# A change to a kernel

A Trainium2 kernel in Tile for eight cores. Each change is traced through the code before it is run; then its result is given, and at the end why.

## The inputs

From the reference program:

~~~python
D_MODEL = 2048
BATCH = 1
SEQ = 256
DEPTH = 1
N_HEADS = 16
HEAD_DIM = 128
D_LIN = N_HEADS * HEAD_DIM
CONV_QKV = 4
CHUNK = 64
POOL_WINDOWS = (2, 4, 8, 16)
N_POOL_GROUPS = len(POOL_WINDOWS)
D_POOL = D_MODEL
POOL_GROUP_DIM = D_POOL // N_POOL_GROUPS
D_FF = 5632
CONV_FFN = 3
EPS = 1e-6
D_IN_PROJ = 4 * D_LIN + 2 * N_HEADS + D_POOL + 2 * D_MODEL
kernel_name = "hybrid_gdn_pool_convglu_trunk"
_drawn_inputs = setup_float32
def setup_float32(seed: int = 0) -> dict:
    key = jax.random.key(0)
    ks = jax.random.split(key, 20)
    f32 = jnp.float32
    def nrm(k, shape, scale):
        return jax.random.normal(k, shape, f32) * scale
    def gain(k, shape):
        return 1.0 + 0.02 * jax.random.normal(k, shape, f32)
    x = jax.random.normal(ks[0], (BATCH, SEQ, D_MODEL), f32)
    a_init = jax.random.uniform(ks[4], (DEPTH, N_HEADS), f32, 1.0, 16.0)
    dt = jnp.exp(jax.random.uniform(ks[5], (DEPTH, N_HEADS), f32, np.log(1e-3), np.log(1e-1)))
    dt_bias = dt + jnp.log(-jnp.expm1(-dt))
    return {
        "x": x,
        "norm_mix_w": gain(ks[1], (DEPTH, D_MODEL)),
        "w_in": nrm(ks[2], (DEPTH, D_MODEL, D_IN_PROJ), D_MODEL ** -0.5),
        "conv_qkv_w": nrm(ks[3], (DEPTH, CONV_QKV, 3 * D_LIN), CONV_QKV ** -0.5),
        "a_log": jnp.log(a_init),
        "dt_bias": dt_bias,
        "gdn_norm_w": gain(ks[6], (DEPTH, HEAD_DIM)),
        "pool_w": nrm(ks[7], (DEPTH, N_POOL_GROUPS, POOL_GROUP_DIM, POOL_GROUP_DIM), POOL_GROUP_DIM ** -0.5),
        "pool_scale": gain(ks[8], (DEPTH, D_POOL)),
        "w_out": nrm(ks[9], (DEPTH, D_MODEL, D_MODEL), D_MODEL ** -0.5),
        "norm_ffn_w": gain(ks[10], (DEPTH, D_MODEL)),
        "w_up": nrm(ks[11], (DEPTH, D_MODEL, 2 * D_FF), D_MODEL ** -0.5),
        "conv_ffn_w": nrm(ks[12], (DEPTH, CONV_FFN, D_FF), CONV_FFN ** -0.5),
        "conv_ffn_b": nrm(ks[13], (DEPTH, D_FF), 0.02),
        "w_down": nrm(ks[14], (DEPTH, D_FF, D_MODEL), D_FF ** -0.5),
        "norm_final_w": gain(ks[15], (D_MODEL,)),
    }
def setup_float32(seed=0):
    import zlib
    import numpy as np
    out = dict(_drawn_inputs(seed))
    spreads = {}
    factors = {'norm_mix_w': 3.73,
     'gdn_norm_w': 26.761,
     'pool_scale': 22.147,
     'norm_ffn_w': 15.191,
     'conv_ffn_b': 21.378,
     'norm_final_w': 7.545}
    for name, (base, spread) in spreads.items():
        noise = np.random.default_rng([zlib.crc32(name.encode()), seed]).standard_normal(out[name].shape)
        drawn = base * np.exp(spread * noise) if base else spread * noise
        out[name] = __import__('jax').numpy.asarray(drawn.astype(out[name].dtype))
    for name, factor in factors.items():
        out[name] = (out[name] * factor).astype(out[name].dtype)
    return out
def setup_inputs():
    return {k: jnp.asarray(v).astype(jnp.bfloat16) for k, v in setup_float32(0).items()}
~~~

## The kernel

This version passes the check below. Parts that the changes do not touch are left out, as marked.

~~~python
import numpy as np
import ml_dtypes
import concourse.bass as bass
from concourse import mybir
AL = mybir.AluOpType
AF = mybir.ActivationFunctionType
BF = mybir.dt.bfloat16
F32 = mybir.dt.float32
I32 = mybir.dt.int32
EPS = 1e-6
G8 = [list(range(8))]
AX8 = ("core_a", "core_b", "hbm")
# ... lines 13 to 32 left out
    triu = (i[:, None] <= i[None, :]).astype(np.float32)
    lev = np.full((128, 128), 99.0, np.float32)
    for li, s in enumerate(NL):
        lev[negmask(s).T != 0] = li
    cb = lev.astype(ml_dtypes.bfloat16)
    pm = np.zeros((8, 128, 386), np.float32)
# ... lines 39 to 48 left out
def kernel(tc, ins, outs):
    nc = tc.nc
    V, S, P, T, SY = nc.vector, nc.scalar, nc.gpsimd, nc.tensor, nc.sync
# ... lines 52 to 62 left out
    ):
        def pj(shape, dt=F32, name="pj"):
            return pp.tile(shape, dt, name=name, tag="pj", bufs=3)
        def ch(shape, dt=F32, name="ch"):
            return pp.tile(shape, dt, name=name, tag="ch", bufs=3)
        def gd(shape, dt=F32, name="gd"):
            return pp.tile(shape, dt, name=name, tag="gd", bufs=2)
        xt = [sb.tile([128, 2048], BF, name=f"xt{b}", tag="b4", bufs=7) for b in range(2)]
        idt = sb.tile([128, 384], BF, name="idt")
        ident, triu, ones = idt[:, 0:128], idt[:, 128:256], idt[:, 256:384]
        triuE = idt[:, 128:384]
        nwr = sb.tile([16, 128], BF, name="nwr")
        rows = sb.tile([5, 128], BF, name="rows")
        adt = sb.tile([128, 4], BF, name="adt")
        cwr = sb.tile([4, 3, 256], BF, name="cwr", tag="rw")
        SY.dma_start(out=idt[:], in_=id_d[:, :])
        S.dma_start(out=nwr[:], in_=ins["norm_mix_w"][0].rearrange("(k p) -> k p", p=128))
# ... lines 80 to 89 left out
        pid_p = P.partition_id()
        pid_v = V.partition_id()
# ... lines 92 to 99 left out
        arE = arena("arE", 8192, "E")
        arK = arena("arK", 3976, "K")
        nmt = arK[:, 3080:3976].rearrange("p (l c) -> p l c", l=7)
# ... lines 103 to 109 left out
        def wseg(t, slot, off, pieces=4):
# ... lines 111 to 113 left out
        wk = wseg(arA, 0, pid * 256 + 2048)
        SY.dma_start(out=cwr[:], in_=ins["conv_qkv_w"][0].rearrange("t (s r) -> t s r", s=3)[:, :, bass.ds(pid * 256, 256)])
        wba = view(arK, 0, 32)
# ... lines 117 to 119 left out
        wpp = wseg(arA, 1, pid * 256 + 8224)
        cb = arK[:, 512:640]
        SY.dma_start(out=cb, in_=cb_d[:, :])
        pmt = arK[:, 640:1026]
        SY.dma_start(out=pmt, in_=pm_d[bass.ds(pid, 1), :, :].rearrange("o p c -> (o p) c"))
        wq = wseg(arA, 2, pid * 256)
        wv = wseg(arB, 0, pid * 256 + 4096)
# ... lines 127 to 129 left out
        plw = view(arK, 1544, 256, 4)
        SY.dma_start(out=plw, in_=ins["pool_w"][0, 0].rearrange("(k p) c -> p k c", p=128))
        wz = wseg(arC, 0, pid * 256 + 6144)
        wga = wseg(arC, 1, pid * 256 + 10272)
        wgb = wseg(arC, 2, pid * 256 + 12320)
        xo = view(arK, 2568, 256, 2)
        fwr = sb.tile([4, 704], BF, name="fwr", tag="rw")
# ... lines 137 to 145 left out
        def load_up():
            t = arena("aru", 12288, "A")
            late["u"] = view(t, 0, 704)
            wload(late["u"], w_up, bass.ds(pid * 704 + 5632, 704), 704, 16)
# ... lines 150 to 164 left out
        lev = cb[:, 0:128]
# ... lines 166 to 169 left out
        onec = sb.tile([128, 1], BF, name="onec")
        V.memset(onec[:], 1.0)
        raw = sb.tile([128, 3, 2, 259], BF, name="raw")
# ... lines 173 to 175 left out
        def rsqrt(src, n, name):
# ... lines 177 to 188 left out
        def rpow(src, n, name):
            y = sb.tile([128, n], F32, name=f"rp_{name}")
            P.tensor_tensor(out=y[:], in0=src, in1=mhalf[:].to_broadcast([128, n]), op=AL.pow)
            return y
        def hilo(src, n, name):
            hl = sb.tile([128, 2, n], BF, name=f"hl_{name}")
            V.tensor_copy(out=hl[:, 0], in_=src)
            V.tensor_tensor(out=hl[:, 1], in0=src, in1=hl[:, 0], op=AL.subtract)
            return hl
        pv = gd([128, 16], BF, name="pv")
        T.transpose(out=pv[:], in_=nwr[:, :], identity=ident[0:16, 0:16])
        nw = sb.tile([128, 16], F32, name="nw")
        V.tensor_copy(out=nw[:], in_=pv[:])
# ... lines 202 to 208 stand in the diff
                bs = slice(b * 128, (b + 1) * 128)
                for g in range(2):
                    pt = (ch if b == 1 and g == 1 else pj)([128, 8, 128], BF, name="pt")
                    for k in range(8):
                        T.transpose(out=pt[:, k, :], in_=xt[b][:, (g * 8 + k) * 128:(g * 8 + k + 1) * 128], identity=ident)
                    if b == 0 or g == 0:
                        V.tensor_tensor(out=hT[:, g * 8:g * 8 + 8, bs], in0=pt[:], in1=nw[:, g * 8:g * 8 + 8].unsqueeze(2).to_broadcast([128, 8, 128]), op=AL.mult)
                    else:
# ... lines 217 to 222 stand in the diff
                T.transpose(out=pc[:, (s * 2 + h) * 4:(s * 2 + h) * 4 + 4], in_=cwr[:, s, h * 128:(h + 1) * 128], identity=ident[0:4, 0:4])
        cwv = sb.tile([128, 24], BF, name="cwv")
        V.tensor_copy(out=cwv[:], in_=pc[:])
        dg = arE[:, 0:3072].rearrange("p (a b) -> p a b", b=128)
        def build_dg(s):
            P.tensor_tensor(
                out=dg[:, s * 8:(s + 1) * 8, :],
                in0=ident.unsqueeze(1).to_broadcast([128, 8, 128]),
# ... lines 231 to 484 stand in the diff
        def half_post(ps, b, name):
            sc = sb.tile([128, 2, 128], BF, name=f"sc_{name}", tag="sc", bufs=2)
            V.tensor_tensor(out=sc[:], in0=ps[:], in1=rB[:, b * 128:(b + 1) * 128].unsqueeze(1).to_broadcast([128, 2, 128]), op=AL.mult)
            th = sb.tile([128, 2, 128], BF, name=f"th_{name}", tag="tg", bufs=2)
            S.activation(out=th[:], in_=sc[:], func=AF.Tanh, scale=0.5)
            return sc, th
        def gate(wt, b, name, between=None):
            ps = pj([128, 2, 128], name=name)
            half_mm(wt, b, ps, 0)
            if between is not None:
                between()
# ... lines 496 to 502 stand in the diff
        def gate_a(b, zz, between=None):
            sc, th = gate(wga, b, "pga", between)
            g0 = sb.tile([128, 2, 128], BF, name="g0", bufs=1)
            V.scalar_tensor_tensor(out=g0[:], in0=th[:], scalar=1.0, in1=zz[:], op0=AL.add, op1=AL.mult)
            g1 = sb.tile([128, 2, 128], BF, name=f"g1{b}")
            V.tensor_scalar(out=g1[:], in0=g0[:], scalar1=gw[:], scalar2=None, op0=AL.mult)
            return g1
        def gate_b(b):
            sc, th = gate(wgb, b, "pgb")
            ybg = sb.tile([128, 2, 128], BF, name=f"ybg{b}")
            V.scalar_tensor_tensor(out=ybg[:], in0=th[:], scalar=1.0, in1=yb[:, :, b * 128:(b + 1) * 128], op0=AL.add, op1=AL.mult)
            return ybg
        mixT, xall, rstB, resid, r8 = ([None] * 2 for _ in range(5))
        def onorm(b):
            sso = sb.tile([128, 2], F32, name=f"sso{b}")
            junk = sb.tile([128, 128], BF, name="junk", bufs=2)
            for h in range(2):
                S.activation(out=junk[:], in_=po[b][:, h, :], func=AF.Square, accum_out=sso[:, h:h + 1])
            fo = sb.tile([128, 2], F32, name=f"fo{b}")
            V.scalar_tensor_tensor(out=fo[:], in0=sso[:], scalar=1.0 / 128, in1=epsq[:, b, :], op0=AL.mult, op1=AL.add)
            fr = rpow(fo[:], 2, f"o{b}")
            on = sb.tile([128, 2, 128], BF, name="on", bufs=1)
            for h in range(2):
                S.activation(out=on[:, h, :], in_=po[b][:, h, :], func=AF.Copy, scale=fr[:, h:h + 1])
            return on
        def mix(b, on, g1, ybg):
            pt = gd([128, 2, 128], BF, name="pto")
            for h in range(2):
                T.transpose(out=pt[:, h, :], in_=on[:, h, :], identity=ident)
            m0 = sb.tile([128, 2, 128], BF, name="m0", bufs=1)
            V.tensor_tensor(out=m0[:], in0=pt[:], in1=g1[:], op=AL.mult)
# ... lines 534 to 539 stand in the diff
                inc = cc.remote_dma_broadcast_einops(dst[:], src[:], remote_sem=rv, repeat="R p f -> S p R f")
# ... lines 541 to 550 stand in the diff
        def wout(b):
            x1w[b] = sb.tile([128, 256], BF, name=f"x1w{b}")
            sqx[b] = sb.tile([128, 2, 128], BF, name="sqx", bufs=1)
            x1T[b] = sb.tile([128, 2, 128], BF, name="x1T", bufs=1)
            for o in range(2):
                ps = (pj, ch)[o]([128, 128], name=f"pwo{o}")
                T.matmul(ps[:], lhsT=xo[:, b, o * 128:(o + 1) * 128], rhs=ident, start=True, stop=False)
                for kt in range(16):
                    T.matmul(ps[:], lhsT=wo[:, kt, o * 128:(o + 1) * 128], rhs=mixT[b][:, kt // 2, (kt % 2) * 128:(kt % 2) * 128 + 128], start=False, stop=kt == 15)
                V.tensor_scalar(out=x1w[b][:, o * 128:(o + 1) * 128], in0=ps[:], scalar1=vec[:, o:o + 1], scalar2=None, op0=AL.mult)
                S.activation(out=sqx[b][:, o, :], in_=ps[:], func=AF.Square)
                V.tensor_copy(out=x1T[b][:, o, :], in_=ps[:])
# ... lines 563 to 574 left out
        class Coll:
            def __init__(self, dsts):
                self.cm = tc.collective(replica_groups=G8, shared_outs=[d[:] for d in dsts], sems=len(dsts))
# ... lines 578 to 580 left out
            def send(self, dst, src, pat="R p f -> S p R f"):
                n = self.idx[id(dst)]
                self.inc[n] = self.cc.remote_dma_broadcast_einops(dst[:], src, remote_sem=self.cc.sems[n], repeat=pat)
            def wait(self, dst):
                n = self.idx[id(dst)]
                self.cc.wait_inc(self.cc.sems[n], self.inc[n], acquire=[dst[:]])
            def close(self):
                self.cm.__exit__(None, None, None)
        def rms_col(b):
            pq = gd([128, 1], name="pq")
            T.matmul(pq[:], lhsT=r8[b][:], rhs=onef[:], start=True, stop=True)
            ms = sb.tile([128, 1], F32, name=f"msf{b}")
# ... lines 593 to 612 left out
        def ffn_tile(b, i, mid=None):
            pg = pj([128, 128], name="pgt")
# ... lines 615 to 619 left out
            pu = ch([128, 128], name="put")
# ... lines 621 to 623 left out
        def gate_post(b, i, pq, fill=None):
            pg, pu = pq
# ... lines 626 to 641 left out
        def up_post(q):
            b, i, pu, ge = q
# ... lines 644 to 725 left out
        with tc.manual_schedule(engines={mybir.EngineType.PE, mybir.EngineType.Pool, mybir.EngineType.DVE}):
# ... lines 727 to 866 left out
~~~

## The check

Each version is built for the chip and then run in the instruction-level simulator with its race detector on. The run must end, and the outputs must be finite and agree with the reference within bounds. A version can fail by a data race, a semaphore race, a deadlock, NaN or inf, wrong values, a read of memory that it has not written, or a refusal by the build. The simulator fills memory that was never written with NaN and refuses most reads of bytes that still belong to an earlier tile. Tile gives a tile its slot at its first write; tiles of one tag take their slots in the order in which the code first writes them, while other ready work may be reordered; a deadlock over slots is found when the kernel is built.

## Change 1, to the kernel above

~~~diff
--- before.py
+++ after.py
@@ -202,7 +202,7 @@
         hT = sb.tile([128, 16, 256], BF, name="hT")
         ss0 = sb.tile([128, 2], F32, name="ss0")
         jx = sb.tile([128, 2048], BF, name="jx", tag="b4", bufs=7)
-        with tc.manual_schedule(engines={mybir.EngineType.Activation}):
+        with tc.manual_schedule(engines={mybir.EngineType.Activation, mybir.EngineType.DVE}):
             for b in range(2):
                 if b == 0:
                     S.activation(out=jx[:], in_=xt[b][:], func=AF.Square, accum_out=ss0[:, b:b + 1])
@@ -217,6 +217,8 @@
                         for k in range(8):
                             S.activation(out=hT[:, 8 + k, bs], in_=pt[:, k, :], func=AF.Copy, scale=nw[:, 8 + k:9 + k])
             S.activation(out=jx[:], in_=xt[1][:], func=AF.Square, accum_out=ss0[:, 1:2])
+            for b in range(2):
+                V.tensor_copy(out=xo[:, b, :], in_=xt[b][:, bass.ds(pid_v * 256, 256)])
         pc = gd([128, 24], BF, name="pc")
         for s in range(3):
             for h in range(2):
@@ -231,254 +233,29 @@
                 in1=cwv[:, s * 8:(s + 1) * 8].unsqueeze(2).to_broadcast([128, 8, 128]),
                 op=AL.mult,
             )
-        build_dg(1)
-        ms = sb.tile([128, 2], F32, name="ms0")
-        V.tensor_scalar(out=ms[:], in0=ss0[:], scalar1=1.0 / 2048, scalar2=EPS, op0=AL.mult, op1=AL.add)
-        rstd = rsqrt(ms[:], 2, "x")
+        yqk = arE[:, 3072:4096].rearrange("p (s h t) -> p s h t", s=2, h=2)
+        sq = sb.tile([128, 2, 2, 256], BF, name="sq", tag="c2", bufs=2)
+        sse = sb.tile([128, 2, 2, 2], F32, name="sse")
+        LT = sb.tile([128, 2, 384], BF, name="LT")
+        PT = sb.tile([128, 2, 384], BF, name="PT")
+        U, X = [None, None], [None, None]
+        epsq = sb.tile([128, 2, 2], F32, name="epsq")
+        yb = sb.tile([128, 2, 256], BF, name="yb", tag="u1")
+        hold = {}
+        po = [None, None]
+        with tc.manual_schedule(engines={mybir.EngineType.Pool}):
+            ms = sb.tile([128, 2], F32, name="ms0")
+            V.tensor_scalar(out=ms[:], in0=ss0[:], scalar1=1.0 / 2048, scalar2=EPS, op0=AL.mult, op1=AL.add)
+            wsel = sb.tile([128, 16, 4], BF, name="wsel")
+            for k in range(2):
+                P.tensor_copy(out=wsel[:, :, 2 * k:2 * k + 2], in_=wba[:, :, bass.ds(pid_p * 2 + 16 * k, 2)])
+            rstd = rpow(ms[:], 2, "x")
+            build_dg(1)
+            build_dg(0)
+            build_dg(2)
         rhl = hilo(rstd[:], 2, "x")
         rB = sb.tile([128, 256], F32, name="rB")
-        prb = gd([128, 256], name="prb")
-        for b in range(2):
-            for i in range(2):
-                T.matmul(prb[:, b * 128:(b + 1) * 128], lhsT=rhl[:, i, b:b + 1].to_broadcast([128, 128]), rhs=ident, start=i == 0, stop=i == 1)
-        V.tensor_copy(out=rB[:], in_=prb[:])
         rB2 = rB[:].unsqueeze(1).to_broadcast([128, 2, 256])
-        wsel = sb.tile([128, 16, 4], BF, name="wsel")
-        for k in range(2):
-            P.tensor_copy(out=wsel[:, :, 2 * k:2 * k + 2], in_=wba[:, :, bass.ds(pid_p * 2 + 16 * k, 2)])
-        build_dg(0)
-        build_dg(2)
-        def proj_pair(wt, name):
-            ps = pj([128, 2, 256], name=name)
-            for o in range(2):
-                for kt in range(16):
-                    T.matmul(ps[:, o, :], lhsT=wt[:, kt, o * 128:(o + 1) * 128], rhs=hT[:, kt, :], start=kt == 0, stop=kt == 15)
-            return ps
-        def proj_stream(wt, name):
-            ps = [[(pj if b == 0 else ch)([128, 128], name=f"{name}{o}{b}") for b in range(2)] for o in range(2)]
-            for g in range(2):
-                for b in range(2):
-                    for kt in range(g * 8, g * 8 + 8):
-                        for o in range(2):
-                            T.matmul(ps[o][b][:], lhsT=wt[:, kt, o * 128:(o + 1) * 128], rhs=hT[:, kt, b * 128:(b + 1) * 128], start=kt == 0, stop=kt == 15)
-            return ps
-        yqk = arE[:, 3072:4096].rearrange("p (s h t) -> p s h t", s=2, h=2)
-        sq = sb.tile([128, 2, 2, 256], BF, name="sq", tag="c2", bufs=2)
-        pss = [None, None]
-        sse = sb.tile([128, 2, 2, 2], F32, name="sse")
-        def qk_branch(s, wt):
-            if s == 1:
-                ps = proj_stream(wt, f"pp{s}")
-                for o in range(2):
-                    for b in range(2):
-                        bs = slice(b * 128, (b + 1) * 128)
-                        V.tensor_tensor(out=raw[:, s, o, 3 + b * 128:131 + b * 128], in0=ps[o][b][:], in1=rB[:, bs], op=AL.mult)
-            else:
-                ps = proj_pair(wt, f"pp{s}")
-                V.tensor_tensor(out=raw[:, s, :, 3:259], in0=ps[:], in1=rB2, op=AL.mult)
-            pcv = pj([128, 2, 256], name="pcv")
-            for h in range(2):
-                for j in range(4):
-                    T.matmul(pcv[:, h, :], lhsT=dg[:, (s * 2 + h) * 4 + j, :], rhs=raw[:, s, h, j:j + 256], start=j == 0, stop=j == 3)
-            th = sb.tile([128, 2, 256], F32, name="th", tag="f2", bufs=2)
-            S.activation(out=th[:], in_=pcv[:], func=AF.Tanh, scale=0.5)
-            V.scalar_tensor_tensor(out=yqk[:, s], in0=th[:], scalar=1.0, in1=pcv[:], op0=AL.add, op1=AL.mult)
-            S.activation(out=sq[:, s], in_=yqk[:, s], func=AF.Square)
-            pss = gd([128, 2, 2], name="pss")
-            for b in range(2):
-                for h in range(2):
-                    T.matmul(pss[:, b, h:h + 1], lhsT=sq[:, s, h, b * 128:(b + 1) * 128], rhs=onec[:], start=True, stop=True)
-            V.tensor_scalar(out=sse[:, s], in0=pss[:], scalar1=4 * EPS, scalar2=None, op0=AL.add)
-        pba = gd([128, 2, 4], name="pba")
-        for b in range(2):
-            for kt in range(16):
-                T.matmul(pba[:, b, :], lhsT=hT[:, kt, b * 128:(b + 1) * 128], rhs=wsel[:, kt, :], start=kt == 0, stop=kt == 15)
-        ba = sb.tile([128, 2, 4], F32, name="ba")
-        V.tensor_tensor(out=ba[:], in0=pba[:], in1=rstd[:].unsqueeze(2).to_broadcast([128, 2, 4]), op=AL.mult)
-        adf = sb.tile([128, 4], F32, name="adf")
-        V.tensor_copy(out=adf[:], in_=adt[:])
-        nea = sb.tile([128, 2], F32, name="nea")
-        S.activation(out=nea[:], in_=adf[:, 0:2], func=AF.Exp)
-        xa = sb.tile([128, 2, 2], F32, name="xa")
-        V.tensor_tensor(out=xa[:], in0=ba[:, :, 2:4], in1=adf[:, 2:4].unsqueeze(1).to_broadcast([128, 2, 2]), op=AL.add)
-        nab = sb.tile([128, 2, 2], F32, name="nab")
-        V.scalar_tensor_tensor(out=nab[:], in0=xa[:], scalar=-1.0, in1=xa[:], op0=AL.mult, op1=AL.min)
-        ex = sb.tile([128, 2, 2], F32, name="ex")
-        S.activation(out=ex[:], in_=nab[:], func=AF.Exp)
-        ln = sb.tile([128, 2, 2], F32, name="ln")
-        S.activation(out=ln[:], in_=ex[:], func=AF.Ln, bias=1.0)
-        sp = sb.tile([128, 2, 2], F32, name="sp")
-        V.scalar_tensor_tensor(out=sp[:], in0=xa[:], scalar=0.0, in1=ln[:], op0=AL.max, op1=AL.add)
-        gg = sb.tile([128, 2, 2], F32, name="gg")
-        V.scalar_tensor_tensor(out=gg[:], in0=sp[:], scalar=-1.0, in1=nea[:].unsqueeze(1).to_broadcast([128, 2, 2]), op0=AL.mult, op1=AL.mult)
-        tb0 = sb.tile([128, 2, 2], F32, name="tb0")
-        tbi = sb.tile([128, 2, 2], F32, name="tbi")
-        V.scalar_tensor_tensor(out=tbi[:], in0=ln[:], scalar=0.0, in1=ba[:, :, 0:2], op0=AL.mult, op1=AL.add)
-        S.activation(out=tb0[:], in_=tbi[:], func=AF.Tanh, scale=0.5)
-        beta = sb.tile([128, 2, 2], F32, name="beta")
-        V.tensor_scalar(out=beta[:], in0=tb0[:], scalar1=0.5, scalar2=0.5, op0=AL.mult, op1=AL.add)
-        ghl = hilo(gg[:].rearrange("p b h -> p (b h)"), 4, "g")
-        pgc = gd([128, 2, 2], name="pgc")
-        pgg = gd([128, 2, 256], name="pgg")
-        for i in range(2):
-            T.matmul(pgc[:, 0, :], lhsT=triu, rhs=ghl[:, i, 0:2], start=i == 0, stop=i == 1)
-        for i in range(2):
-            T.matmul(pgc[:, 1, :], lhsT=ones, rhs=ghl[:, i, 0:2], start=i == 0, stop=False)
-            T.matmul(pgc[:, 1, :], lhsT=triu, rhs=ghl[:, i, 2:4], start=False, stop=i == 1)
-        for h in range(2):
-            for i in range(2):
-                T.matmul(pgg[:, h, :], lhsT=ghl[:, i, h:h + 1].to_broadcast([128, 128]), rhs=triuE, start=i == 0, stop=False)
-                T.matmul(pgg[:, h, 128:256], lhsT=ghl[:, i, 2 + h:3 + h].to_broadcast([128, 128]), rhs=triu, start=False, stop=i == 1)
-        for li in range(7):
-            V.tensor_scalar(out=nmt[:, li, :], in0=lev, scalar1=float(li), scalar2=-1.0, op0=AL.is_equal, op1=AL.mult)
-        gcol = sb.tile([128, 2, 2], F32, name="gcol")
-        V.tensor_copy(out=gcol[:], in_=pgc[:])
-        qk_branch(1, wk)
-        DT = sb.tile([128, 2, 384], BF, name="DT")
-        for h in range(2):
-            E = sb.tile([128, 384], F32, name="E", tag="f2", bufs=2)
-            if h == 0:
-                V.tensor_scalar(out=E[:, 0:256], in0=pgg[:, h, :], scalar1=gcol[:, 0, h:h + 1], scalar2=0.0, op0=AL.subtract, op1=AL.min)
-                V.tensor_scalar(out=E[:, 256:384], in0=pgg[:, h, 128:256], scalar1=gcol[:, 1, h:h + 1], scalar2=0.0, op0=AL.subtract, op1=AL.min)
-            else:
-                S.activation(out=E[:, 0:256], in_=pgg[:, h, :], func=AF.Relu, scale=-1.0, bias=gcol[:, 0, h:h + 1])
-                S.activation(out=E[:, 256:384], in_=pgg[:, h, 128:256], func=AF.Relu, scale=-1.0, bias=gcol[:, 1, h:h + 1])
-            S.activation(out=DT[:, h, :], in_=E[:], func=AF.Exp, scale=1.0 if h == 0 else -1.0)
-        cc_ = sb.tile([128, 2, 2], F32, name="cc_")
-        V.reciprocal(out=cc_[:], in_=sse[:, 1])
-        cj = sb.tile([128, 2, 2], F32, name="cj")
-        V.tensor_tensor(out=cj[:], in0=cc_[:], in1=beta[:], op=AL.mult)
-        LT = sb.tile([128, 2, 384], BF, name="LT")
-        PT = sb.tile([128, 2, 384], BF, name="PT")
-        def gram(s, dst):
-            for h in range(2):
-                pg = gd([128, 384], name="pg")
-                T.matmul(pg[:, 0:256], lhsT=yqk[:, 1, h, 0:128], rhs=yqk[:, s, h, :], start=True, stop=True)
-                T.matmul(pg[:, 256:384], lhsT=yqk[:, 1, h, 128:256], rhs=yqk[:, s, h, 128:256], start=True, stop=True)
-                V.scalar_tensor_tensor(out=dst[:, h, 0:256], in0=pg[:, 0:256], scalar=cj[:, 0, h:h + 1], in1=DT[:, h, 0:256], op0=AL.mult, op1=AL.mult)
-                V.scalar_tensor_tensor(out=dst[:, h, 256:384], in0=pg[:, 256:384], scalar=cj[:, 1, h:h + 1], in1=DT[:, h, 256:384], op0=AL.mult, op1=AL.mult)
-        gram(1, LT)
-        def diag(m):
-            return LT[:].rearrange("p h (b t) -> p h b t", t=128)[:, :, 0:3:2, :]
-        for b in range(2):
-            V.tensor_copy(out=xo[:, b, :], in_=xt[b][:, bass.ds(pid_v * 256, 256)])
-        LS = []
-        for li in range(7):
-            t = arE[:, 4096 + 512 * li:4608 + 512 * li].rearrange("p (h b t) -> p h b t", h=2, b=2)
-            (V if li < 4 else P).tensor_tensor(out=t, in0=diag(LT), in1=nmt[:, li, :].unsqueeze(1).unsqueeze(1).to_broadcast([128, 2, 2, 128]), op=AL.mult)
-            LS.append(t)
-        rsk = rpow(sse[:, 1].rearrange("p b h -> p (b h)"), 4, "k")
-        rtk = sb.tile([128, 4], F32, name="rtk")
-        V.tensor_tensor(out=rtk[:], in0=rsk[:], in1=sse[:, 1].rearrange("p b h -> p (b h)"), op=AL.mult)
-        U, X = [None, None], [None, None]
-        for b in range(2):
-            XU = sb.tile([128, 2, 2, 128], BF, name=f"XU{b}", bufs=2)
-            pl = ch([128, 2, 128], BF, name="pl")
-            for h in range(2):
-                T.transpose(out=pl[:, h, :], in_=LS[0][:, h, b, :], identity=ident)
-            V.tensor_tensor(out=XU[:, 0], in0=pl[:], in1=ident.unsqueeze(1).to_broadcast([128, 2, 128]), op=AL.add)
-            V.tensor_tensor(out=XU[:, 1], in0=LS[0][:, :, b, :], in1=ident.unsqueeze(1).to_broadcast([128, 2, 128]), op=AL.add)
-            X[b], U[b] = XU[:, 0], XU[:, 1]
-        for li in range(1, 7):
-            last = li == 6
-            for b in range(2):
-                p1 = ch([128, 2, 128], name="p1")
-                for h in range(2):
-                    T.matmul(p1[:, h, :], lhsT=LS[li][:, h, b, :], rhs=X[b][:, h, :], start=True, stop=True)
-                W = sb.tile([128, 2, 128], BF, name=f"W{b}", bufs=2)
-                V.tensor_tensor(out=W[:], in0=p1[:], in1=ident.unsqueeze(1).to_broadcast([128, 2, 128]), op=AL.add)
-                p2 = ch([128, 2, 2, 128], name="p2")
-                XU = sb.tile([128, 2, 2, 128], BF, name=f"XU{b}", bufs=2)
-                if not last:
-                    for h in range(2):
-                        T.matmul(p2[:, 0, h, :], lhsT=U[b][:, h, :], rhs=W[:, h, :], start=True, stop=True)
-                    S.copy(out=XU[:, 0], in_=p2[:, 0])
-                for h in range(2):
-                    T.matmul(p2[:, 1, h, :], lhsT=W[:, h, :], rhs=U[b][:, h, :], start=True, stop=True)
-                if b == 0:
-                    V.tensor_copy(out=XU[:, 1], in_=p2[:, 1])
-                else:
-                    S.copy(out=XU[:, 1], in_=p2[:, 1])
-                X[b], U[b] = XU[:, 0], XU[:, 1]
-        u = sb.tile([128, 2, 256], BF, name="u", tag="u1")
-        ps = [pj([128, 256], name=f"pu{b}") for b in range(2)]
-        for kt in range(16):
-            for b in range(2):
-                T.matmul(ps[b][:], lhsT=hT[:, kt, b * 128:(b + 1) * 128], rhs=wpp[:, kt, :], start=kt == 0, stop=kt == 15)
-        for b in range(2):
-            S.activation(out=u[:, b, :], in_=ps[b][:], func=AF.Copy, scale=rstd[:, b:b + 1])
-        pld = sb.tile([128, 512], BF, name="pld")
-        ps = pj([128, 2, 256], name="pm")
-        for m in range(2):
-            T.matmul(ps[:, m, :], lhsT=u[:, 0, m * 128:(m + 1) * 128], rhs=pmt[:, 0:256], start=True, stop=False)
-            T.matmul(ps[:, m, 128:256], lhsT=u[:, 1, m * 128:(m + 1) * 128], rhs=pmt[:, 256:384], start=False, stop=True)
-        S.copy(out=pld[:], in_=ps[:].rearrange("p m t -> p (m t)"))
-        pall = [sb.tile([128, 8, 256], BF, name=f"pall{m}", tag="b4", bufs=7) for m in range(2)]
-        with tc.collective(replica_groups=G8, shared_outs=[pall[0][:], pall[1][:]], sems=1) as cc:
-            (rv,) = cc.sems
-            inc = 0
-            for m in range(2):
-                inc += cc.remote_dma_broadcast_einops(pall[m][:], pld[:, m * 256:(m + 1) * 256], remote_sem=rv, repeat="R p f -> S p R f")
-            cc.wait_inc(rv, inc, acquire=[pall[0][:], pall[1][:]])
-        qk_branch(0, wq)
-        epsq = sb.tile([128, 2, 2], F32, name="epsq")
-        V.tensor_scalar(out=epsq[:], in0=sse[:, 0], scalar1=128 * EPS, scalar2=None, op0=AL.mult)
-        ps = proj_pair(wv, "pp2")
-        V.tensor_tensor(out=raw[:, 2, :, 3:259], in0=ps[:], in1=rB2, op=AL.mult)
-        pcv = pj([128, 2, 256], name="pcv")
-        for b in range(2):
-            for h in range(2):
-                for j in range(4):
-                    T.matmul(pcv[:, b, h * 128:(h + 1) * 128], lhsT=raw[:, 2, h, b * 128 + j:b * 128 + j + 128], rhs=dg[:, (4 + h) * 4 + j, :], start=j == 0, stop=j == 3)
-        th = sb.tile([128, 2, 256], F32, name="th", tag="f2", bufs=2)
-        S.activation(out=th[:], in_=pcv[:], func=AF.Tanh, scale=0.5)
-        yv = sb.tile([128, 2, 256], BF, name="yv")
-        V.scalar_tensor_tensor(out=yv[:], in0=th[:], scalar=1.0, in1=pcv[:], op0=AL.add, op1=AL.mult)
-        vh = sb.tile([128, 2, 2, 128], BF, name="vh")
-        for b in range(2):
-            for h in range(2):
-                V.tensor_scalar(out=vh[:, b, h, :], in0=yv[:, b, h * 128:(h + 1) * 128], scalar1=rtk[:, 2 * b + h:2 * b + h + 1], scalar2=0.5, op0=AL.mult, op1=AL.mult)
-        gram(0, PT)
-        for b in range(2):
-            sl = PT[:, :, 256 * b:256 * b + 128]
-            P.affine_select(out=sl, in_=sl, pattern=[[0, 2], [1, 128]], compare_op=AL.is_ge, fill=0.0, base=0, channel_multiplier=-1)
-        load_up()
-        po = [None, None]
-        pw = ch([128, 2, 128], name="pw")
-        for h in range(2):
-            T.matmul(pw[:, h, :], lhsT=U[0][:, h, :], rhs=vh[:, 0, h, :], start=True, stop=True)
-        w1 = sb.tile([128, 2, 128], BF, name="w1")
-        S.copy(out=w1[:], in_=pw[:])
-        po[0] = gd([128, 2, 128], name="po0")
-        for h in range(2):
-            T.matmul(po[0][:, h, :], lhsT=PT[:, h, 0:128], rhs=w1[:, h, :], start=True, stop=True)
-        pv2 = gd([128, 6], BF, name="pv2")
-        T.transpose(out=pv2[:, 0:5], in_=rows[:, :], identity=ident[0:5, 0:5])
-        vec = sb.tile([128, 5], F32, name="vec")
-        V.tensor_copy(out=vec[:], in_=pv2[:, 0:5])
-        hps = sb.tile([128, 2], F32, name="hps")
-        V.tensor_scalar(out=hps[:], in0=vec[:, 2:4], scalar1=0.5, scalar2=None, op0=AL.mult)
-        gw = sb.tile([128, 1], F32, name="gw")
-        V.tensor_scalar(out=gw[:], in0=vec[:, 4:5], scalar1=0.25, scalar2=None, op0=AL.mult)
-        pf = gd([128, 6, 4], BF, name="pf")
-        for i in range(6):
-            m = 128 if i < 5 else 64
-            T.transpose(out=pf[0:m, i, :], in_=fwr[:, i * 128:i * 128 + m], identity=ident[0:4, 0:4])
-        fv = sb.tile([128, 6, 4], F32, name="fv")
-        V.tensor_copy(out=fv[:, 0:5, :], in_=pf[:, 0:5, :])
-        V.tensor_copy(out=fv[0:64, 5, :], in_=pf[0:64, 5, :])
-        mk = sb.tile([128, 1], F32, name="mk")
-        V.tensor_copy(out=mk[:], in_=pmt[:, 384:385])
-        yb = sb.tile([128, 2, 256], BF, name="yb", tag="u1")
-        psel = sb.tile([128, 2, 2, 256], BF, name="psel", tag="c2", bufs=2)
-        for m in range(2):
-            V.tensor_copy(out=psel[:, m], in_=pall[m][:, bass.ds((pid_v // 2) * 2, 2), :])
-        ps = pj([128, 2, 256], name="py")
-        for o in range(2):
-            for m in range(4):
-                T.matmul(ps[:, o, :], lhsT=plw[:, m, o * 128:(o + 1) * 128], rhs=psel[:, m % 2, m // 2, :], start=m == 0, stop=m == 3)
-        for o in range(2):
-            S.activation(out=yb[:, o, :], in_=ps[:, o, :], func=AF.Copy, scale=hps[:, o:o + 1])
         def half_mm(wt, b, ps, o):
             for kt in range(16):
                 T.matmul(ps[:, o, :], lhsT=wt[:, kt, o * 128:(o + 1) * 128], rhs=hT[:, kt, b * 128:(b + 1) * 128], start=kt == 0, stop=kt == 15)
@@ -496,7 +273,10 @@
             half_mm(wt, b, ps, 1)
             return half_post(ps, b, name)
         def gate_z(b, between=None):
-            sc, th = gate(wz, b, "pz", between)
+            return z_gate(*gate(wz, b, "pz", between))
+        def z_post(ps, b):
+            return z_gate(*half_post(ps, b, "pz"))
+        def z_gate(sc, th):
             zz = sb.tile([128, 2, 128], BF, name="zz", bufs=1)
             V.scalar_tensor_tensor(out=zz[:], in0=th[:], scalar=1.0, in1=sc[:], op0=AL.add, op1=AL.mult)
             return zz
@@ -534,6 +314,291 @@
             mx = sb.tile([128, 256], BF, name=f"mx{b}")
             V.tensor_tensor(out=mx[:].rearrange("p (h t) -> p h t", h=2), in0=m0[:], in1=ybg[:], op=AL.add)
             return mx
+        def conv_post(s, h, pcv):
+            th = sb.tile([128, 256], F32, name="th", tag="f2", bufs=2)
+            S.activation(out=th[:], in_=pcv[:, h, :], func=AF.Tanh, scale=0.5)
+            V.scalar_tensor_tensor(out=yqk[:, s, h, :], in0=th[:], scalar=1.0, in1=pcv[:, h, :], op0=AL.add, op1=AL.mult)
+            S.activation(out=sq[:, s, h, :], in_=yqk[:, s, h, :], func=AF.Square)
+        def conv_mm(s, h, j, pcv):
+            T.matmul(pcv[:, h, :], lhsT=dg[:, (s * 2 + h) * 4 + j, :], rhs=raw[:, s, h, j:j + 256], start=j == 0, stop=j == 3)
+        def norms(s):
+            pss = gd([128, 2, 2], name="pss")
+            for b in range(2):
+                for h in range(2):
+                    T.matmul(pss[:, b, h:h + 1], lhsT=sq[:, s, h, b * 128:(b + 1) * 128], rhs=onec[:], start=True, stop=True)
+            V.tensor_scalar(out=sse[:, s], in0=pss[:], scalar1=4 * EPS, scalar2=None, op0=AL.add)
+        def gram_mm(s, h, pool=gd):
+            pg = pool([128, 384], name="pg")
+            T.matmul(pg[:, 0:256], lhsT=yqk[:, 1, h, 0:128], rhs=yqk[:, s, h, :], start=True, stop=True)
+            T.matmul(pg[:, 256:384], lhsT=yqk[:, 1, h, 128:256], rhs=yqk[:, s, h, 128:256], start=True, stop=True)
+            return pg
+        def gram_post(h, pg, dst, cj, DT):
+            V.scalar_tensor_tensor(out=dst[:, h, 0:256], in0=pg[:, 0:256], scalar=cj[:, 0, h:h + 1], in1=DT[:, h, 0:256], op0=AL.mult, op1=AL.mult)
+            V.scalar_tensor_tensor(out=dst[:, h, 256:384], in0=pg[:, 256:384], scalar=cj[:, 1, h:h + 1], in1=DT[:, h, 256:384], op0=AL.mult, op1=AL.mult)
+        def stream():
+            ps = [pj([128, 256], name=f"pu{b}") for b in range(2)]
+            for kt in range(16):
+                for b in range(2):
+                    T.matmul(ps[b][:], lhsT=hT[:, kt, b * 128:(b + 1) * 128], rhs=wpp[:, kt, :], start=kt == 0, stop=kt == 15)
+                    yield
+            u = sb.tile([128, 2, 256], BF, name="u", tag="u1")
+            for b in range(2):
+                S.activation(out=u[:, b, :], in_=ps[b][:], func=AF.Copy, scale=rstd[:, b:b + 1])
+            def proj(ps, wt, o):
+                for kt in range(16):
+                    T.matmul(ps[:, o, :], lhsT=wt[:, kt, o * 128:(o + 1) * 128], rhs=hT[:, kt, :], start=kt == 0, stop=kt == 15)
+                    yield
+            pq = pj([128, 2, 256], name="pp0")
+            yield from proj(pq, wq, 0)
+            pld = sb.tile([128, 512], BF, name="pld")
+            pm = pj([128, 2, 256], name="pm")
+            for m in range(2):
+                T.matmul(pm[:, m, :], lhsT=u[:, 0, m * 128:(m + 1) * 128], rhs=pmt[:, 0:256], start=True, stop=False)
+                yield
+                T.matmul(pm[:, m, 128:256], lhsT=u[:, 1, m * 128:(m + 1) * 128], rhs=pmt[:, 256:384], start=False, stop=True)
+                yield
+            S.copy(out=pld[:], in_=pm[:].rearrange("p m t -> p (m t)"))
+            pall = [sb.tile([128, 8, 256], BF, name=f"pall{m}", tag="b4", bufs=7) for m in range(2)]
+            with tc.collective(replica_groups=G8, shared_outs=[pall[0][:], pall[1][:]], sems=1) as cc:
+                (rv,) = cc.sems
+                inc = 0
+                for m in range(2):
+                    inc += cc.remote_dma_broadcast_einops(pall[m][:], pld[:, m * 256:(m + 1) * 256], remote_sem=rv, repeat="R p f -> S p R f")
+                cc.wait_inc(rv, inc, acquire=[pall[0][:], pall[1][:]])
+            yield from proj(pq, wq, 1)
+            load_up()
+            V.tensor_tensor(out=raw[:, 0, :, 3:259], in0=pq[:], in1=rB2, op=AL.mult)
+            pv_ = pj([128, 2, 256], name="pp2")
+            yield from proj(pv_, wv, 0)
+            pcv = pj([128, 2, 256], name="pcv")
+            for h in range(2):
+                for j in range(4):
+                    conv_mm(0, h, j, pcv)
+                    yield
+                conv_post(0, h, pcv)
+            yield from proj(pv_, wv, 1)
+            V.tensor_tensor(out=raw[:, 2, :, 3:259], in0=pv_[:], in1=rB2, op=AL.mult)
+            norms(0)
+            V.tensor_scalar(out=epsq[:], in0=sse[:, 0], scalar1=128 * EPS, scalar2=None, op0=AL.mult)
+            for h in range(2):
+                pg = gram_mm(0, h)
+                gram_post(h, pg, PT, hold["cj"], hold["DT"])
+                yield
+                yield
+            for b in range(2):
+                sl = PT[:, :, 256 * b:256 * b + 128]
+                P.affine_select(out=sl, in_=sl, pattern=[[0, 2], [1, 128]], compare_op=AL.is_ge, fill=0.0, base=0, channel_multiplier=-1)
+            pz = pj([128, 2, 128], name="pz")
+            half_mm(wz, 0, pz, 0)
+            for _ in range(8):
+                yield
+            pcv = pj([128, 2, 256], name="pcv")
+            for b in range(2):
+                for h in range(2):
+                    for j in range(4):
+                        T.matmul(pcv[:, b, h * 128:(h + 1) * 128], lhsT=raw[:, 2, h, b * 128 + j:b * 128 + j + 128], rhs=dg[:, (4 + h) * 4 + j, :], start=j == 0, stop=j == 3)
+                    yield
+                    yield
+            th = sb.tile([128, 2, 256], F32, name="th", tag="f2", bufs=2)
+            S.activation(out=th[:], in_=pcv[:], func=AF.Tanh, scale=0.5)
+            yv = sb.tile([128, 2, 256], BF, name="yv")
+            V.scalar_tensor_tensor(out=yv[:], in0=th[:], scalar=1.0, in1=pcv[:], op0=AL.add, op1=AL.mult)
+            hold["yv"] = yv
+            half_mm(wz, 0, pz, 1)
+            hold["zz"] = z_post(pz, 0)
+            for _ in range(8):
+                yield
+            psel = sb.tile([128, 2, 2, 256], BF, name="psel", tag="c2", bufs=2)
+            for m in range(2):
+                V.tensor_copy(out=psel[:, m], in_=pall[m][:, bass.ds((pid_v // 2) * 2, 2), :])
+            py = pj([128, 2, 256], name="py")
+            for o in range(2):
+                for m in range(4):
+                    T.matmul(py[:, o, :], lhsT=plw[:, m, o * 128:(o + 1) * 128], rhs=psel[:, m % 2, m // 2, :], start=m == 0, stop=m == 3)
+                    yield
+            hold["py"] = py
+        st_ = stream()
+        def fill(n):
+            for _ in range(n):
+                if next(st_, 0) == 0:
+                    break
+        with tc.manual_schedule(engines={mybir.EngineType.PE}):
+            ps = [[(pj if b == 0 else ch)([128, 128], name=f"pp1{o}{b}") for b in range(2)] for o in range(2)]
+            def k_mm(g, b):
+                for kt in range(g * 8, g * 8 + 8):
+                    for o in range(2):
+                        T.matmul(ps[o][b][:], lhsT=wk[:, kt, o * 128:(o + 1) * 128], rhs=hT[:, kt, b * 128:(b + 1) * 128], start=kt == 0, stop=kt == 15)
+            k_mm(0, 0)
+            k_mm(1, 0)
+            k_mm(0, 1)
+            k_mm(1, 1)
+            prb = gd([128, 256], name="prb")
+            for b in range(2):
+                for i in range(2):
+                    T.matmul(prb[:, b * 128:(b + 1) * 128], lhsT=rhl[:, i, b:b + 1].to_broadcast([128, 128]), rhs=ident, start=i == 0, stop=i == 1)
+            V.tensor_copy(out=rB[:], in_=prb[:])
+            for o in range(2):
+                for b in range(2):
+                    bs = slice(b * 128, (b + 1) * 128)
+                    V.tensor_tensor(out=raw[:, 1, o, 3 + b * 128:131 + b * 128], in0=ps[o][b][:], in1=rB[:, bs], op=AL.mult)
+            pba = gd([128, 2, 4], name="pba")
+            for b in range(2):
+                for kt in range(16):
+                    T.matmul(pba[:, b, :], lhsT=hT[:, kt, b * 128:(b + 1) * 128], rhs=wsel[:, kt, :], start=kt == 0, stop=kt == 15)
+            ba = sb.tile([128, 2, 4], F32, name="ba")
+            V.tensor_tensor(out=ba[:], in0=pba[:], in1=rstd[:].unsqueeze(2).to_broadcast([128, 2, 4]), op=AL.mult)
+            adf = sb.tile([128, 4], F32, name="adf")
+            V.tensor_copy(out=adf[:], in_=adt[:])
+            nea = sb.tile([128, 2], F32, name="nea")
+            S.activation(out=nea[:], in_=adf[:, 0:2], func=AF.Exp)
+            xa = sb.tile([128, 2, 2], F32, name="xa")
+            V.tensor_tensor(out=xa[:], in0=ba[:, :, 2:4], in1=adf[:, 2:4].unsqueeze(1).to_broadcast([128, 2, 2]), op=AL.add)
+            nab = sb.tile([128, 2, 2], F32, name="nab")
+            V.scalar_tensor_tensor(out=nab[:], in0=xa[:], scalar=-1.0, in1=xa[:], op0=AL.mult, op1=AL.min)
+            ex = sb.tile([128, 2, 2], F32, name="ex")
+            S.activation(out=ex[:], in_=nab[:], func=AF.Exp)
+            ln = sb.tile([128, 2, 2], F32, name="ln")
+            S.activation(out=ln[:], in_=ex[:], func=AF.Ln, bias=1.0)
+            sp = sb.tile([128, 2, 2], F32, name="sp")
+            V.scalar_tensor_tensor(out=sp[:], in0=xa[:], scalar=0.0, in1=ln[:], op0=AL.max, op1=AL.add)
+            gg = sb.tile([128, 2, 2], F32, name="gg")
+            V.scalar_tensor_tensor(out=gg[:], in0=sp[:], scalar=-1.0, in1=nea[:].unsqueeze(1).to_broadcast([128, 2, 2]), op0=AL.mult, op1=AL.mult)
+            tb0 = sb.tile([128, 2, 2], F32, name="tb0")
+            tbi = sb.tile([128, 2, 2], F32, name="tbi")
+            V.scalar_tensor_tensor(out=tbi[:], in0=ln[:], scalar=0.0, in1=ba[:, :, 0:2], op0=AL.mult, op1=AL.add)
+            S.activation(out=tb0[:], in_=tbi[:], func=AF.Tanh, scale=0.5)
+            beta = sb.tile([128, 2, 2], F32, name="beta")
+            V.tensor_scalar(out=beta[:], in0=tb0[:], scalar1=0.5, scalar2=0.5, op0=AL.mult, op1=AL.add)
+            ghl = hilo(gg[:].rearrange("p b h -> p (b h)"), 4, "g")
+            pcv = pj([128, 2, 256], name="pcv")
+            fill(4)
+            for h in range(2):
+                for j in range(4):
+                    conv_mm(1, h, j, pcv)
+                conv_post(1, h, pcv)
+            fill(2)
+            pgc = gd([128, 2, 2], name="pgc")
+            pgg = gd([128, 2, 256], name="pgg")
+            for i in range(2):
+                T.matmul(pgc[:, 0, :], lhsT=triu, rhs=ghl[:, i, 0:2], start=i == 0, stop=i == 1)
+            for i in range(2):
+                T.matmul(pgc[:, 1, :], lhsT=ones, rhs=ghl[:, i, 0:2], start=i == 0, stop=False)
+                T.matmul(pgc[:, 1, :], lhsT=triu, rhs=ghl[:, i, 2:4], start=False, stop=i == 1)
+            for h in range(2):
+                for i in range(2):
+                    T.matmul(pgg[:, h, :], lhsT=ghl[:, i, h:h + 1].to_broadcast([128, 128]), rhs=triuE, start=i == 0, stop=False)
+                    T.matmul(pgg[:, h, 128:256], lhsT=ghl[:, i, 2 + h:3 + h].to_broadcast([128, 128]), rhs=triu, start=False, stop=i == 1)
+            gcol = sb.tile([128, 2, 2], F32, name="gcol")
+            V.tensor_copy(out=gcol[:], in_=pgc[:])
+            DT = sb.tile([128, 2, 384], BF, name="DT")
+            for h in range(2):
+                E = sb.tile([128, 384], F32, name="E", tag="f2", bufs=2)
+                if h == 0:
+                    V.tensor_scalar(out=E[:, 0:256], in0=pgg[:, h, :], scalar1=gcol[:, 0, h:h + 1], scalar2=0.0, op0=AL.subtract, op1=AL.min)
+                    V.tensor_scalar(out=E[:, 256:384], in0=pgg[:, h, 128:256], scalar1=gcol[:, 1, h:h + 1], scalar2=0.0, op0=AL.subtract, op1=AL.min)
+                else:
+                    S.activation(out=E[:, 0:256], in_=pgg[:, h, :], func=AF.Relu, scale=-1.0, bias=gcol[:, 0, h:h + 1])
+                    S.activation(out=E[:, 256:384], in_=pgg[:, h, 128:256], func=AF.Relu, scale=-1.0, bias=gcol[:, 1, h:h + 1])
+                S.activation(out=DT[:, h, :], in_=E[:], func=AF.Exp, scale=1.0 if h == 0 else -1.0)
+            hold["DT"] = DT
+            fill(6)
+            pgs = [gram_mm(1, 0), gram_mm(1, 1, ch)]
+            norms(1)
+            cc_ = sb.tile([128, 2, 2], F32, name="cc_")
+            V.reciprocal(out=cc_[:], in_=sse[:, 1])
+            cj = sb.tile([128, 2, 2], F32, name="cj")
+            V.tensor_tensor(out=cj[:], in0=cc_[:], in1=beta[:], op=AL.mult)
+            hold["cj"] = cj
+            for li in range(7):
+                V.tensor_scalar(out=nmt[:, li, :], in0=lev, scalar1=float(li), scalar2=-1.0, op0=AL.is_equal, op1=AL.mult)
+            for h in range(2):
+                gram_post(h, pgs[h], LT, cj, DT)
+            diag = LT[:].rearrange("p h (b t) -> p h b t", t=128)[:, :, 0:3:2, :]
+            LS = []
+            for li in range(7):
+                t = arE[:, 4096 + 512 * li:4608 + 512 * li].rearrange("p (h b t) -> p h b t", h=2, b=2)
+                (V if li < 4 else P).tensor_tensor(out=t, in0=diag, in1=nmt[:, li, :].unsqueeze(1).unsqueeze(1).to_broadcast([128, 2, 2, 128]), op=AL.mult)
+                LS.append(t)
+            rsk = rpow(sse[:, 1].rearrange("p b h -> p (b h)"), 4, "k")
+            rtk = sb.tile([128, 4], F32, name="rtk")
+            V.tensor_tensor(out=rtk[:], in0=rsk[:], in1=sse[:, 1].rearrange("p b h -> p (b h)"), op=AL.mult)
+            fill(22)
+            pls = []
+            for b in range(2):
+                pl = ch([128, 2, 128], BF, name="pl")
+                for h in range(2):
+                    T.transpose(out=pl[:, h, :], in_=LS[0][:, h, b, :], identity=ident)
+                pls.append(pl)
+            for b in range(2):
+                XU = sb.tile([128, 2, 2, 128], BF, name=f"XU{b}", bufs=2)
+                V.tensor_tensor(out=XU[:, 0], in0=pls[b][:], in1=ident.unsqueeze(1).to_broadcast([128, 2, 128]), op=AL.add)
+                V.tensor_tensor(out=XU[:, 1], in0=LS[0][:, :, b, :], in1=ident.unsqueeze(1).to_broadcast([128, 2, 128]), op=AL.add)
+                X[b], U[b] = XU[:, 0], XU[:, 1]
+            fill(5)
+            for li in range(1, 7):
+                last = li == 6
+                W = []
+                for b in range(2):
+                    p1 = ch([128, 2, 128], name="p1")
+                    for h in range(2):
+                        T.matmul(p1[:, h, :], lhsT=LS[li][:, h, b, :], rhs=X[b][:, h, :], start=True, stop=True)
+                    w = sb.tile([128, 2, 128], BF, name=f"W{b}", bufs=2)
+                    V.tensor_tensor(out=w[:], in0=p1[:], in1=ident.unsqueeze(1).to_broadcast([128, 2, 128]), op=AL.add)
+                    W.append(w)
+                fill(4)
+                for b in range(2):
+                    p2 = ch([128, 2, 2, 128], name="p2")
+                    XU = sb.tile([128, 2, 2, 128], BF, name=f"XU{b}", bufs=2)
+                    if not last:
+                        for h in range(2):
+                            T.matmul(p2[:, 0, h, :], lhsT=U[b][:, h, :], rhs=W[b][:, h, :], start=True, stop=True)
+                        S.copy(out=XU[:, 0], in_=p2[:, 0])
+                    for h in range(2):
+                        T.matmul(p2[:, 1, h, :], lhsT=W[b][:, h, :], rhs=U[b][:, h, :], start=True, stop=True)
+                    if b == 0:
+                        V.tensor_copy(out=XU[:, 1], in_=p2[:, 1])
+                    else:
+                        S.copy(out=XU[:, 1], in_=p2[:, 1])
+                    X[b], U[b] = XU[:, 0], XU[:, 1]
+                fill(3)
+            fill(1000)
+            vh = sb.tile([128, 2, 2, 128], BF, name="vh")
+            for b in range(2):
+                for h in range(2):
+                    V.tensor_scalar(out=vh[:, b, h, :], in0=hold["yv"][:, b, h * 128:(h + 1) * 128], scalar1=rtk[:, 2 * b + h:2 * b + h + 1], scalar2=0.5, op0=AL.mult, op1=AL.mult)
+            pv2 = gd([128, 6], BF, name="pv2")
+            T.transpose(out=pv2[:, 0:5], in_=rows[:, :], identity=ident[0:5, 0:5])
+            vec = sb.tile([128, 5], F32, name="vec")
+            V.tensor_copy(out=vec[:], in_=pv2[:, 0:5])
+            hps = sb.tile([128, 2], F32, name="hps")
+            V.tensor_scalar(out=hps[:], in0=vec[:, 2:4], scalar1=0.5, scalar2=None, op0=AL.mult)
+            gw = sb.tile([128, 1], F32, name="gw")
+            V.tensor_scalar(out=gw[:], in0=vec[:, 4:5], scalar1=0.25, scalar2=None, op0=AL.mult)
+            pf = gd([128, 6, 4], BF, name="pf")
+            for i in range(6):
+                m = 128 if i < 5 else 64
+                T.transpose(out=pf[0:m, i, :], in_=fwr[:, i * 128:i * 128 + m], identity=ident[0:4, 0:4])
+            fv = sb.tile([128, 6, 4], F32, name="fv")
+            V.tensor_copy(out=fv[:, 0:5, :], in_=pf[:, 0:5, :])
+            V.tensor_copy(out=fv[0:64, 5, :], in_=pf[0:64, 5, :])
+            mk = sb.tile([128, 1], F32, name="mk")
+            V.tensor_copy(out=mk[:], in_=pmt[:, 384:385])
+            zz = hold["zz"]
+            for o in range(2):
+                S.activation(out=yb[:, o, :], in_=hold["py"][:, o, :], func=AF.Copy, scale=hps[:, o:o + 1])
+            pw = ch([128, 2, 128], name="pw")
+            for h in range(2):
+                T.matmul(pw[:, h, :], lhsT=U[0][:, h, :], rhs=vh[:, 0, h, :], start=True, stop=True)
+            w1 = sb.tile([128, 2, 128], BF, name="w1")
+            S.copy(out=w1[:], in_=pw[:])
+            def first_po():
+                po[0] = gd([128, 2, 128], name="po0")
+                for h in range(2):
+                    T.matmul(po[0][:, h, :], lhsT=PT[:, h, 0:128], rhs=w1[:, h, :], start=True, stop=True)
+            g1 = gate_a(0, zz, first_po)
+            on = onorm(0)
+            ybg = gate_b(0)
+            mx = mix(0, on, g1, ybg)
         def allgather(dst, src):
             with tc.collective(replica_groups=G8, shared_outs=[dst[:]], sems=1) as cc:
                 (rv,) = cc.sems
@@ -541,10 +606,6 @@
                 cc.wait_inc(rv, inc, acquire=[dst[:]])
         def arena4(name):
             return sb.tile([128, 8, 256], BF, name=name, tag="b4", bufs=7)
-        on = onorm(0)
-        g1 = gate_a(0, gate_z(0))
-        ybg = gate_b(0)
-        mx = mix(0, on, g1, ybg)
         mixT[0] = arena4("mixT0")
         allgather(mixT[0], mx)
         x1w, x1k, rr, sqx, x1T, rs = ([None] * 2 for _ in range(6))
~~~

### Trace

1. The hunks, in order.
 - Hunk 1: DVE joins the manual schedule around the `hT` build.
 - Hunk 2: the `xo` copies move up to the end of that block.
 - Hunk 3: `rstd` comes from `rpow` on Pool; `wsel` and the three `build_dg` calls go into a Pool-ordered block. The old body from `prb` to `yb` leaves. `yqk`, `sq`, `sse`, `LT`, `PT`, `epsq`, `yb`, `hold` and `po` are named early.
 - Hunk 4: `gate_z` is split into `z_post` and `z_gate`.
 - Hunk 5: helper functions, a generator `stream()` and a PE-ordered block that pulls matmuls from it with `fill(n)`. Tags touched: pj (3 banks), ch (3), gd (2), u1, c2, f2, b4, A.
 - Hunk 6: the old calls of `onorm(0)`, `gate_a`, `gate_b` and `mix` leave; they now end the PE block.

2. Hunks 1 and 2. `xo` is `view(arK, 2568, 256, 2)`, columns 2568 to 3079. Its neighbours are `plw` at 1544 to 2567 and `nmt` from 3080, so there is no overlap. `xt` is read on DVE with `pid_v`, which is taken earlier. The only DVE work ahead of it in the block is the three `hT` products, which depend on transposes and `nw`. No later producer is needed, so the fixed DVE order cannot stall on itself.

3. Hunk 3: does Pool's fixed order close a cycle? Its order is `wsel` (needs `wba`, a DMA), `rpow` (needs `ms`, from `ss0`), then `dg` 1, 0, 2 (needs `cwv`). `ss0[:, 1:2]` is written by the last ACT Square, which needs `xt[1]` and `jx` and, in the fixed ACT order, comes behind the Copies that read `pt` and `nw`. `cwv` comes from `pc`, transposed before the PE block. None of these needs a later Pool instruction. Operands are SBUF only, so Pool's lack of a PSUM port is respected. `mhalf` is made in lines left out; `rpow` already used it for `rsk`. The base of the power is a mean square plus EPS, positive, so no NaN arises.

4. Names: who writes what before the first read?
 - `gate_a` reads `gw` and `half_post` reads `rB`; both are kernel variables, assigned before the calls. `rB` is filled from `prb` before the stream's `raw` products and `z_post`.
 - `hold["DT"]` and `hold["cj"]` are read in the stream after 32+16+4+16+16+8+16 = 124 yields.
 - Calls to `fill` before both are set total 4+2+6 = 12, and calls before `fill(1000)` total 12+22+5+6·7 = 81. So call 125 falls inside `fill(1000)`, after both are set.
 - `next(st_, 0) == 0` compares None on a yield and 0 at the end. The stream has 144 yields, so `fill(1000)` exhausts it and `yv`, `zz` and `py` exist afterwards.
 - `k_mm` closes over the kernel's `ps`; the stream's `ps` is a local.

5. pj slots, three banks, in PE order. The three `pt` come first, then `pp1` o=0 and o=1 for b=0. `fill(4)` writes `pu0` and `pu1` before `conv_mm(1, ...)` writes `pcv`, although `pcv` is named first. `pu0` takes the third bank; `pu1` and `pcv` take the two that the `raw` products release. Those products need `rB`, hence `prb`, which PE issues earlier. Then:
 - call 33 writes `pq`, in the bank freed by `conv_post(1, ...)`;
 - `pm` (call 49) follows `u`, which frees both `pu` banks;
 - `pv_` (call 69) is beside `pq`, with `pm` gone after `S.copy`;
 - `pcv` follows; at most `pq`, `pv_`, `pcv` are live;
 - `pz`, the value `pcv` and `py` are three, with `pv_` read into `raw` already.
 After that `pga` needs one bank: `pz` and `pcv` have been read by then. No request lacks a bank that an earlier instruction frees.

6. gd, two banks: `pgc`, `pgg`, `pg`, `pss`. `pg` of h=0 stays live until `gram_post`, which needs `cj`, which needs `sse` from `norms(1)`. Would `pss` be shut out? `pg` takes the bank that `gcol` frees, and `pss` the bank that the E operations free. The second gram goes elsewhere: `gram_mm(1, 1, ch)`. With both in gd the cycle would be real; here that argument removes it. Later `norms(0)`, two grams, `pv2`, `pf`, `po0` and `pto` each have an earlier reader that frees a bank.

7. ch, three banks: the gram `pg` is released by `gram_post`, and `pl` 0 and 1 follow. At each level `p1` b=0, `p1` b=1, `p2` b=0, `p2` b=1: the fourth waits for the W addition of b=0, which depends only on `p1`. `XU` has two buffers, and the old U is read by the matmuls into `p2` before the next level overwrites its slot. At li=6 `p2[:, 0]` is neither written nor read.

8. SBUF tags. `yb` is named before `u` with tag u1, but its slot comes at its first write, after `fill(1000)`; `u`'s last reader is `pm`. c2 holds `sq` and `psel`, two slots. f2 sees the two `th` of K, `E` twice, two `th` of Q, then V's; each has readers that come before the next needed write. b4 has seven slots against `xt` ×2, `jx` and `pall` ×2 so far. `load_up` reuses tag A right after `proj(pq, wq, 1)`; arA holds `wk`, `wpp` and `wq`, whose last reads are all issued by then.

9. PSUM groups that PE now interleaves. `fill` places matmuls of other tiles between groups, and each tile owns a bank. Inside a tile: `pq` finishes o=0 at kt=15 before o=1 starts, with `pm` between; `pz` halves likewise. The Trainium skill's PSUM page says `first_mm` clears written-bits over the bank, not data, so a closed half survives the start of the other. In `pm`, the second matmul adds to columns 128:256 whose bits the first set. `pu0` and `pu1` alternate by kt in separate banks.

10. `conv_post(s, 0, pcv)` has ACT and DVE reading half 0 while PE is next to write half 1 of the same bank. Is this the collision of which the PSUM page warns? Tile orders any same-bank pair of two engines within a tensor, so the h=1 matmuls wait for these reads. The reads wait on h=0 only, so the order is acyclic. DVE takes one PSUM input there, `pcv`; `th` is in SBUF.

11. The collective. Its `with` body contains no yield, so it opens and closes in one resume. Both sends precede `wait_inc(rv, inc, ...)` with the summed increment, as in the removed block, and `psel` reads `pall` after the acquire. The send depends on `pm`, reached at call 49 in the level loop, which needs nothing from another core. The next collective opens only after this one closes.

12. Tail. `first_po` runs between the halves of `pga`, with `w1` and `PT` ready after `fill(1000)`; `affine_select` on `PT` was traced before. `onorm(0)` follows `po[0]` and `epsq`. `zz` is passed as a tile, the same arithmetic as `gate_z(0)`. `vec`, `hps`, `gw`, `fv` and `mk` are all still written.

13. Forecast: no fault was found. The riskiest new access is the PSUM slot chain under fixed PE order, `pg` against `pss` in gd, and `gram_mm(1, 1, ch)` closes it. The residue is the collective emitted inside a PE-ordered block, together with lines left out. A pass is expected; a slot deadlock would be the likeliest failure.

Verdict before the run: it passes the check (chance of passing: 83 in 100).

### Result

The version passed the check.

## Why change 1 passed

A near version deadlocked:

~~~text
concourse.bass_interp.DeadlockException: Deadlock detected!
Tile pss_534 (needed by I-535, InstMatmult from kernel.py::328) is waiting for a slot of tag 'gd' of pool 'ps' (bufs=2); all of that tag's slots are held by pg_528, pg_531.
Tile aru_763 (needed by I-764, InstDMACopy from kernel.py::106) is waiting for a slot of tag 'A' of pool 'wt' (bufs=1); all of that tag's slots are held by arA_158.
If the tiles on a line above must be live at the same time, raise bufs= for their tag or give some of them another tag.
Core 0, ins I-536, InstMatmult from kernel.py::328 deadlocked waiting for instruction I-535, InstMatmult from kernel.py::328 to start in instruction I-536
[cut]
~~~

From that version to this one:

~~~diff
--- before.py
+++ after.py
@@ -328,6 +328,6 @@
                     T.matmul(pss[:, b, h:h + 1], lhsT=sq[:, s, h, b * 128:(b + 1) * 128], rhs=onec[:], start=True, stop=True)
             V.tensor_scalar(out=sse[:, s], in0=pss[:], scalar1=4 * EPS, scalar2=None, op0=AL.add)
-        def gram_mm(s, h):
-            pg = gd([128, 384], name="pg")
+        def gram_mm(s, h, pool=gd):
+            pg = pool([128, 384], name="pg")
             T.matmul(pg[:, 0:256], lhsT=yqk[:, 1, h, 0:128], rhs=yqk[:, s, h, :], start=True, stop=True)
             T.matmul(pg[:, 256:384], lhsT=yqk[:, 1, h, 128:256], rhs=yqk[:, s, h, 128:256], start=True, stop=True)
@@ -503,5 +503,5 @@
             hold["DT"] = DT
             fill(6)
-            pgs = [gram_mm(1, h) for h in range(2)]
+            pgs = [gram_mm(1, 0), gram_mm(1, 1, ch)]
             norms(1)
             cc_ = sb.tile([128, 2, 2], F32, name="cc_")
~~~

The easiest place to break was the fixed PE order `pgs = [gram_mm(1, 0), gram_mm(1, 1, ch)]` followed by `norms(1)`. `gd` has `bufs=2`. A gram's `pg` is released only by `gram_post`, which reads `cj`. `cj` is computed from `cc_`, the reciprocal of `sse[:, 1]`, and `norms(1)` writes `sse` from `pss`, itself a `gd` tile. Two grams in `gd` would therefore hold both banks until `pss` had been written, and `pss` could not be written until one bank was free.

Passing `ch` for the second gram breaks that cycle. `gd` then holds one `pg`, and `pss` takes the bank that the reads of `pgg` release.

The near version built both with `gram_mm(1, h)` in `gd`. Its message says so: `pss_534` waits for tag 'gd', "held by pg_528, pg_531". The second line, `aru_763` waiting for `arA_158`, is likely a consequence: `wq`, in `arA`, still has reads behind the stalled matmul.

The deciding rule comes from the code and the message: once every slot of its tag is held, a new tile gets one only after a holder's last use has run. A slot deadlock found in the build leaves no program for a chip.

The trace in hindsight. The forecast was right. Step 6 decided it: it named the `pg`, `cj`, `sse`, `pss` cycle and the argument `ch` that removes it, which the near version's message bears out.

Step 4 is false in "= 124 yields": 32+16+4+16+16+8+16 is 108, so `hold["cj"]` is first read on call 109, not "call 125". That still falls inside `fill(1000)`, since only 81 calls come before `fill(1000)`; the total of 144 is right.

Step 12 is false in "`affine_select` on `PT` was traced before": no earlier step traces it. It stands in the stream after the two `gram_post` calls into `PT`, ahead of `first_po`.

Step 3 rested partly on left-out lines for `mhalf`. The result settles step 13's doubts about the collective and a slot deadlock, for this check only.

To carry over. When a change fixes the PE order, check for each PSUM tag whether the tiles still held wait, through their readers, for a later tile of that same tag. Count the live tiles against `bufs`.
